# Hybrid block: attention and state-space groups, gated merge, convolutional feed-forward network

A Trainium2 kernel in Tile, and a series of changes to it. Each change is traced through the code, then its result is given.

The kernel works through eight groups; for each it multiplies units of weights with the normed input `hn`, convolves the state-space operands, runs attention and the scan, and leaves `yatt` and `yn` tiles for the merge and the feed-forward part. Weight units are loaded as `raw`, split into `hi` and `lo` halves by ScalarE and VectorE (half of the first unit is multiplied unsplit), and multiplied on TensorE so that three products, `hi` by high, `hi` by low and `lo` by high, add up, in PSUM alone or, after `mm_wide` and `mm_halves`, with a last addition on VectorE. Small per-group steps (`small_1`, `small_2`, `late_pb`) stand between the large products, so that their PSUM tiles in "ss" and "at" and their SBUF tiles in "yg" and "pair" rotate through a fixed number of slots. Semaphores are set from the recorded accesses, a tile waits for a slot of its tag, and `manual_schedule` blocks and `issue_after` edges fix order where the code asks for it.

## The inputs

The reference program's inputs, by name, type and shape:

~~~text
x: float32 [1, 256, 1024]
norm1_w: float32 [1, 1024]
w_in: float32 [1, 1024, 11296]
b_gate: float32 [1, 2048]
ssd_conv_w: float32 [1, 4, 4096]
ssd_conv_b: float32 [1, 4096]
ssd_dt_bias: float32 [1, 32]
ssd_a_log: float32 [1, 32]
ssd_d: float32 [1, 32]
ssd_norm_w: float32 [1, 2048]
w_ssd_proj: float32 [1, 2048, 1024]
w_att_proj: float32 [1, 1024, 1024]
w_out: float32 [1, 1024, 1024]
norm2_w: float32 [1, 1024]
w_ffn_up: float32 [1, 1024, 5632]
ffn_conv_w: float32 [1, 3, 2816]
ffn_conv_b: float32 [1, 2816]
w_ffn_down: float32 [1, 2816, 1024]
norm_f_w: float32 [1024]
~~~

## The kernel

This version passes the check below. Parts that the changes do not touch are left out, as marked.

~~~python
from contextlib import ExitStack
import numpy as np
import concourse.bass as bass
import concourse.tile as tile
from concourse import mybir
F32 = mybir.dt.float32
U16 = mybir.dt.uint16
F32R = mybir.dt.float32r
I32 = mybir.dt.int32
AF = mybir.ActivationFunctionType
ALU = mybir.AluOpType
PSUM = bass.MemoryType.PSUM
DRAM = bass.MemoryType.DRAM
PE_ONLY = {mybir.EngineType.PE}
IN_ORDER = {mybir.EngineType.PE, mybir.EngineType.Activation, mybir.EngineType.DVE}
P = 128
T = 256
D = 1024
KD = D // P
NG = 8
NH = 32
EPS = 1e-6
FH = 2816
NF = FH // P
C_N1, C_N2 = 0, 8
C_NW, C_D = 24, 40
C_CW, C_CB = 56, 184
C_FW, C_FB = 216, 282
C_DTB, C_AL = 304, 336
NPAR = 368
C_ID = 256
C_SEL = C_ID + P
C_MASK = C_SEL + NH
HEAD = [0] + [KD + 512 * k for k in (1, 2, 3, 4, 6, 8)]
WARM = 7
X_TURNED = (2, 4, 6)
BY_DRAM = (1, 6)
def block_kernel(tc, xtok_d, head_d, par_d, nf_d, con_d, rope_d, win_d, wgate_d, bg_d, watt_d, wssd_d, wout_d, wup_d, wdn_d, out_d):
    nc = tc.nc
    st = ExitStack()
    pool = lambda name, bufs=1, **kw: st.enter_context(tc.tile_pool(name=name, bufs=bufs, **kw))
    with st:
        const = pool("const")
# ... lines 44 to 48 left out
        ps_s = st_s.enter_context(tc.tile_pool(name="ps_s", bufs=1, space=PSUM))
        work = pool("work")
        par = const.tile([P, NPAR], F32, name="par")
        con = const.tile([P, C_MASK + 6 * P], F32, name="con")
        rope = const.tile([P, 2, T], F32, name="rope")
        head = const.tile([P, KD + 4 * D], F32, name="head")
# ... lines 55 to 62 left out
        ones = const.tile([P, P], F32, name="ones")
        nc.vector.memset(ones, 1.0)
        mhalf = const.tile([P, 2], F32, name="mhalf")
        nc.gpsimd.memset(mhalf, -0.5)
        one1 = const.tile([P, 1], F32, name="one1")
        nc.scalar.activation(one1, ones[:, 0:1], AF.Abs_reciprocal_sqrt)
        warm = ps_mm.tile([P, 2, T], F32, tag="mm", bufs=4, name="warm")
# ... lines 70 to 72 left out
        def flat(ap):
            return ap.rearrange("p a b -> p (a b)")
        def col(c):
            return par[:, c : c + 1]
        def new_pair(name):
            return pairs.tile([P, 2, T], F32R, tag="pair", bufs=32, name=name)
        def load_raw(src, nk=KD, cuts=((0, KD),)):
            raw = wpool.tile([P, 8, 256], F32, tag="raw", bufs=3, name="raw")
            for k0, k1 in cuts:
                k1 = min(k1, nk)
                nc.sync.dma_start(raw[:, k0:k1], src[:, k0:k1])
            return raw
        def split_high(raw, k0, n):
            hi = wpool.tile([P, 4, 256], F32R, tag="hi", bufs=4, name="hi")
            split_half.hi = nc.scalar.activation(hi[:, :n], raw[:, k0 : k0 + n], AF.Copy)
            return hi
        def split_half(raw, k0, n, hi=None):
            hi = hi or split_high(raw, k0, n)
            split_half.last_hi = split_half.hi_before
            split_half.hi_before = split_half.hi
            lo = wpool.tile([P, 4, 256], F32R, tag="lo", bufs=4, name="lo")
            split_half.lo = nc.vector.tensor_tensor(lo[:, :n], raw[:, k0 : k0 + n], hi[:, :n].bitcast(F32),
                                                    op=ALU.subtract)
            return hi, lo, n
        split_half.hi_before = None
        def split_unit(raw, nk=KD):
            return [split_half(raw, k0, min(4, nk - k0)) for k0 in range(0, nk, 4)]
# ... lines 100 to 110 left out
        DOWN = ((0, 2), (2, 6), (6, 10), (10, 14), (14, 18), (18, 22))
        seq += [(wdn_d[h, :, 2 * a : 2 * b], 2 * (b - a)) for h in range(2) for a, b in DOWN]
        raws, units = [], []
        def load_to(n):
            while len(raws) < min(n, len(seq)):
                raws.append(load_raw(*seq[len(raws)], cuts=((0, KD),) if raws else ((4, KD), (0, 4))))
        def next_unit():
            i = next_unit.i
            next_unit.i += 1
            load_to(i + 3)
            split_to(i + 2)
            return units[i]
        def split_to(n):
            while len(units) < min(n, len(seq)):
                i = len(units)
                units.append(split_unit(raws[i], seq[i][1]))
        next_unit.i = 0
        def mm_passes(ps, halves, act, passes, first=True, k0=0):
            tiles = [(w, kk) for *w, n in halves for kk in range(n)]
            jobs = [(w, x, k, m) for ws in passes for k in range(len(tiles)) for w, x in ws for m in range(2)]
            with tc.manual_schedule(engines=PE_ONLY):
                for i, (w, x, k, m) in enumerate(jobs):
                    wt, kk = tiles[k]
                    nc.tensor.matmul(ps[:, m, :], wt[w][:, kk, m * P : m * P + P], act[k0 + k][:, x, :],
                                     start=first and i == 0, stop=i == len(jobs) - 1)
        def mm_unit(ps, halves, act, first=True, last=True, k0=0, apart=False):
            tiles = [(hi, lo, kk) for hi, lo, n in halves for kk in range(n)]
            nk = len(tiles)
            km = [(k, m) for k in range(nk) for m in range(2)]
            if apart:
                km.sort(key=lambda x: x[1])
                ps = [p[:, 0, :] for p in ps]
            else:
                ps = [ps[:, m, :] for m in range(2)]
            with tc.manual_schedule(engines=PE_ONLY):
                for k, m in km:
                    hi, lo, kk = tiles[k]
                    xh, xl = act[k0 + k][:, 0, :], act[k0 + k][:, 1, :]
                    wh = hi[:, kk, m * P : m * P + P]
                    wl = lo[:, kk, m * P : m * P + P]
                    a = first and k == 0 and (m == 0 or apart)
                    z = last and k == nk - 1 and (m == 1 or apart)
                    nc.tensor.matmul(ps[m], wh, xh, start=a, stop=False)
                    nc.tensor.matmul(ps[m], wh, xl, start=False, stop=False)
                    nc.tensor.matmul(ps[m], wl, xh, start=False, stop=z)
        def mm_wide(ps, halves, act, k0=0, nk=KD):
            tiles = [(hi, lo, kk) for hi, lo, n in halves for kk in range(n)]
            with tc.manual_schedule(engines=PE_ONLY):
                for k, (hi, lo, kk) in enumerate(tiles, k0):
                    for m in range(2):
                        nc.tensor.matmul(flat(ps[m]), hi[:, kk, m * P : m * P + P], flat(act[k]), start=(k == 0),
                                         stop=False)
                for k, (hi, lo, kk) in enumerate(tiles, k0):
                    for m in range(2):
                        nc.tensor.matmul(ps[m][:, 1], lo[:, kk, m * P : m * P + P], act[k][:, 0, :], start=False,
                                         stop=(k == nk - 1))
        def mm_halves(ps, halves, act):
            tiles = [(hi, lo, kk) for hi, lo, n in halves for kk in range(n)]
            with tc.manual_schedule(engines=PE_ONLY):
                for m in range(2):
                    for k, (hi, lo, kk) in enumerate(tiles):
                        nc.tensor.matmul(flat(ps[m]), hi[:, kk, m * P : m * P + P], flat(act[k]), start=(k == 0),
                                         stop=False)
                    for k, (hi, lo, kk) in enumerate(tiles):
                        nc.tensor.matmul(ps[m][:, 1], lo[:, kk, m * P : m * P + P], act[k][:, 0, :], start=False,
                                         stop=(k == KD - 1))
        def joined(dst, ps):
            for m in range(2):
                nc.scalar.activation(dst[:, m], ps[m][:, 1], AF.Copy)
                nc.vector.tensor_tensor(dst[:, m], ps[m][:, 0], dst[:, m], op=ALU.add)
        def mm_tok(ps, halves, act, k0, nk, by_token=False, cs=(0, 1), cols=slice(0, 512), apart=False):
            kt = [(hi, lo, kk) for hi, lo, n in halves for kk in range(0, n, 2)]
            order = [(k, c) for k in range(len(kt)) for c in cs]
            if by_token:
                order.sort(key=lambda x: x[1])
            with tc.manual_schedule(engines=PE_ONLY):
                for k, c in order:
                    hi, lo, kk = kt[k]
                    wh, wl = (w[:, kk : kk + 2].rearrange("p a b -> p (a b)")[:, cols] for w in (hi, lo))
                    xh, xl = (act[k0 + k][:, i, c * P : c * P + P] for i in range(2))
                    o = ps[c].rearrange("p a b -> p (a b)")
                    o = o[:, 0 : cols.stop - cols.start] if apart else o[:, cols]
                    nc.tensor.matmul(o, xh, wh, start=(k == 0 if apart else k0 + k == 0), stop=False)
                    nc.tensor.matmul(o, xh, wl, start=False, stop=False)
                    nc.tensor.matmul(o, xl, wh, start=False, stop=(k0 + k == nk - 1))
        def mm_tile():
            return ps_mm.tile([P, 2, T], F32, tag="mm", bufs=4, name="mm")
        def split_pair(dst, src):
            nc.scalar.activation(dst[:, 0, :], src, AF.Copy)
            nc.vector.tensor_tensor(dst[:, 1, :], src, dst[:, 0, :].bitcast(F32), op=ALU.subtract)
        def rms_rstd(y, parts, inv_n, more=None):
            n = y.shape[1]
            v, h, a = (work.tile([P, 2], F32, tag=t, bufs=2, name=t)[:, 0:n] for t in ("rv", "rh", "ra"))
# ... lines 204 to 215 left out
        def rms_stat(sqs, inv_n):
            ps = ps_s.tile([P, 2, T], F32, tag="ss", bufs=2, name="stat")
# ... lines 218 to 223 left out
            y = work.tile([P, 2], F32, tag="ry", bufs=2, name="ry")
            v, a = (work.tile([P, 2], F32, tag=t, bufs=2, name=t) for t in ("rv", "ra"))
# ... lines 226 to 233 left out
        def rms_bcast(y):
            pb = ps_s.tile([P, 2, T], F32, tag="ss", bufs=2, name="pb")
            for c in range(2):
                nc.tensor.matmul(pb[:, 0, c * P : c * P + P], y[:, c : c + 1].to_broadcast([P, P]), ident,
                                 start=True, stop=True)
            return pb[:, 0, :]
        def scaled_pairs(name, srcs, ws):
            ps = [new_pair(name) for _ in srcs]
            for p, src, w in zip(ps, srcs, ws):
                nc.scalar.activation(p[:, 0, :], src, AF.Identity, scale=w)
            for p, src, w in zip(ps, srcs, ws):
                nc.vector.scalar_tensor_tensor(p[:, 1, :], src, w, p[:, 0, :].bitcast(F32), op0=ALU.mult,
                                               op1=ALU.subtract)
            return ps
        ssp_st = ExitStack()
        ssp = ssp_st.enter_context(tc.tile_pool(name="ssp", bufs=1))
        st_in = ExitStack()
        inp = st_in.enter_context(tc.tile_pool(name="inp", bufs=1))
        chan = head[:, KD:].rearrange("p (k two n) -> p k two n", k=KD, two=2)
        xk = [chan[:, k, 0] for k in range(KD)]
        vk = [chan[:, k, 1] for k in range(KD)]
        xw = inp.tile([P, KD, T], F32, name="xw")
        sq = inp.tile([P, KD, T], F32, name="sq")
        for a, b in zip(HEAD, HEAD[1:]):
            nc.sync.dma_start(head[:, a:b], head_d[P * a : P * b].rearrange("(p n) -> p n", p=P))
        nc.sync.dma_start(con[:, 0:C_MASK], con_d[:, 0:C_MASK])
# ... lines 260 to 264 left out
        eps = const.tile([P, 1], F32, name="eps")
        mh, root, rr, rstd1 = (work.tile([P, 2], F32, name=n) for n in ("n1mh", "n1r", "n1rr", "rstd1"))
        vt0 = ssp.tile([P, 2, T], F32, tag="vt", bufs=2, name="vt")
        ps_dt = ps_s.tile([P, 2, T], F32, tag="ss", bufs=2, name="ps_dt")
        hn = [new_pair("hn") for _ in range(KD)]
        dtp = inp.tile([P, T], F32, name="dtp")
        hnf = [sq[:, k] for k in range(KD)]
        with tc.manual_schedule(engines=IN_ORDER):
            nc.vector.memset(eps, EPS)
            psv = mm_tile()
            stat = ps_s.tile([P, 2, T], F32, tag="at", bufs=2, name="stat")
            def v_raw(k, c):
                nc.tensor.matmul(psv[:, c, :], xw[:, k, c * P : c * P + P], vk[k], start=(k == 0 and c == 0),
                                 stop=(k == KD - 1 and c == 1))
            def weigh(k):
                nc.vector.tensor_scalar(xw[:, k], xk[k], head[:, k : k + 1], None, op0=ALU.mult)
            def add(a, b):
                nc.vector.tensor_tensor(sq[:, a], sq[:, a], sq[:, b], op=ALU.add)
            def stats():
                for c in range(2):
                    nc.tensor.matmul(stat[:, 0, c : c + 1], sq[:, 0, c * P : c * P + P], ones[:, 0:1], start=(c == 0),
                                     stop=(c == 1))
            for k in range(4):
                nc.scalar.activation(sq[:, k], xk[k], AF.Square)
                weigh(k)
                if k:
                    add(0, k)
            for k in range(4, KD, 2):
                nc.scalar.activation(sq[:, k : k + 2], chan[:, k : k + 2, 0], AF.Square)
                weigh(k)
                weigh(k + 1)
                add(k, k + 1)
                add(0, k)
            for k in range(KD):
                if k == KD - 1:
                    stats()
                for c in range(2):
                    v_raw(k, c)
            nc.scalar.activation(root, stat[:, 0, 0:2], AF.Abs_reciprocal_sqrt, scale=1.0 / D, bias=eps)
            nc.vector.tensor_scalar(mh, stat[:, 0, 0:2], -0.5 / D, -0.5 * EPS, op0=ALU.mult, op1=ALU.add)
            nc.vector.tensor_tensor(rr, root, root, op=ALU.mult)
            nc.vector.tensor_tensor(rr, rr, mh, op=ALU.mult)
# ... lines 307 to 309 left out
            for k in range(KD):
                j = NH * (k % 4)
                nc.tensor.matmul(ps_dt[j : j + NH, 0, :], wdt[:, k], xw[:, k], start=(k < 4), stop=(k >= KD - 4))
            psbc = mm_tile()
            def normed(k):
                nc.vector.tensor_tensor(hnf[k], xw[:, k], rb1, op=ALU.mult)
            def high(k):
                return nc.scalar.activation(hn[k][:, 0, :], hnf[k], AF.Copy).ins
            def low(k):
                return nc.vector.tensor_tensor(hn[k][:, 1, :], hnf[k], hn[k][:, 0, :].bitcast(F32), op=ALU.subtract).ins
            for k in range(4):
                normed(k)
                for m in range(2):
                    nc.tensor.matmul(psbc[:, m], raws[0][:, k, m * P : m * P + P], hnf[k], start=(k == 0 and m == 0),
                                     stop=False)
            nc.scalar.activation(dtp, ps_dt[:, 0, :], AF.Copy)
            for k in range(4, KD):
# ... lines 327 to 331 left out
            ps_dt2 = ps_s.tile([P, 2, T], F32, tag="at", bufs=2, name="ps_dt2")
            for c in range(2):
                nc.tensor.matmul(ps_dt2[:, 0, c * NH : c * NH + NH], dtp[:, c * P : c * P + P], sel, start=True, stop=True)
            mm_passes(psbc, [half0], hn, ([(0, 0)], [(1, 0)], [(0, 1)]), first=False, k0=4)
            for c in range(2):
                nc.scalar.activation(vt0[:, c], psv[:, c], AF.Identity, scale=rstd1[:, c : c + 1])
# ... lines 338 to 348 left out
        def conv_silu(dst, src, cts):
            accs = [work.tile([P, T], F32, tag="cacc", bufs=4, name="cacc") for _ in range(2)]
            w = lambda m, j: col(C_CW + 4 * cts[m] + j)
            for m in range(2):
                nc.scalar.activation(accs[m], src[:, m], AF.Identity, bias=col(C_CB + cts[m]), scale=w(m, 3))
            for m in range(2):
                acc = accs[m]
                for s in (1, 2, 3):
                    nc.vector.scalar_tensor_tensor(acc[:, s:], src[:, m, : T - s], w(m, 3 - s), acc[:, s:],
                                                   op0=ALU.mult, op1=ALU.add)
                th = work.tile([P, T], F32, tag="tanh", bufs=2, name="th")
                nc.scalar.activation(th, acc, AF.Tanh)
                nc.vector.scalar_tensor_tensor(dst[:, m], th, 1.0, acc, op0=ALU.add, op1=ALU.mult)
        S = [dict() for _ in range(NG)]
        S[0]["vt"] = S[1]["vt"] = vt0
        yatt = [None] * 8
        yn = [None] * 16
        def u_bc(g):
            hv = next_unit()
            ps = mm_tile() if g else psbc
            if g:
                mm_unit(ps, hv, hn)
            bc = S[g]["bc"] = ssp.tile([P, 2, T], F32, tag="bc", bufs=1, name="bc")
            conv_silu(bc, ps, (16 + g, 24 + g))
        def u_x(g):
            hv = next_unit()
            xs = S[g]["xs"] = ssp.tile([P, 2, T], F32, tag="xs", bufs=2, name="xs")
            if g > 1:
                ps = [mm_tile(), mm_tile()]
                mm_halves(ps, hv, hn)
                joined(xs, ps)
                S[g]["x_ps"] = xs
                return
            ps = S[g]["x_ps"] = mm_tile()
            if g:
                mm_unit(ps, hv, hn)
            else:
                mm_passes(ps, hv, hn, ([(0, 0), (0, 1)], [(1, 0)]))
        def load_acs(g):
            acsB = S[g]["acsB"] = ssp.tile([P, 4, T], F32, tag="acsB", bufs=1, name="acsB")
            nc.gpsimd.dma_start(acsB, acsT_d[4 * g : 4 * g + 4, :].partition_broadcast(P))
        def u_qk(g):
            hv = next_unit()
            def conv_x():
                with tc.issue_after(split_half.lo.ins):
                    conv_silu(S[g]["xs"], S[g]["x_ps"], (2 * g, 2 * g + 1))
            if g < 2:
                conv_x()
            ps = [mm_tile(), mm_tile()]
            for i in range(2):
                mm_wide(ps, hv[i : i + 1], hn, k0=4 * i)
            raw = atp.tile([P, 2, T], F32, tag="qkraw", bufs=1, name="qkraw")
            for m in range(2):
                S[g]["qk_copy"] = nc.scalar.activation(raw[:, m], ps[m][:, 1], AF.Copy)
            for m in range(2):
                nc.vector.tensor_tensor(raw[:, m], ps[m][:, 0], raw[:, m], op=ALU.add)
            if g != 1:
                split_to(next_unit.i + 2)
            if g > 1:
                conv_x()
            S[g]["qk_raw"] = raw
        def turn_qk(g):
            raw = S[g]["qk_raw"]
            qk = S[g]["qk"] = atp.tile([P, 2, T], F32, tag="qk", bufs=2, name="qk")
            cosb = rope[:, 0:1, :].to_broadcast([P, 2, T])
            sn = atp.tile([P, 2, T], F32, tag="qksin", bufs=1, name="qksin")
            sinb = rope[:, 1:2, :].to_broadcast([P, 2, T])
            with tc.issue_after(split_half.lo.ins):
                nc.vector.tensor_tensor(qk, raw, cosb, op=ALU.mult)
                S[g]["qk_turn"] = nc.vector.tensor_tensor(sn, raw, sinb, op=ALU.mult)
            nc.gpsimd.dma_start(qk[48:80:2], sn[49:80:2], accum_op=ALU.add)
            nc.gpsimd.dma_start(qk[49:80:2], sn[48:80:2], accum_op=ALU.add)
        def u_v(g):
            hv = next_unit()
            ps = mm_tile()
            with tc.manual_schedule(engines=PE_ONLY):
                k = 0
                for hi, lo, n in hv:
                    for kk in range(n):
                        for c in range(2):
                            xh, xl = (hn[k][:, i, c * P : c * P + P] for i in range(2))
                            nc.tensor.matmul(ps[:, c, :], xh, hi[:, kk], start=(k == 0 and c == 0), stop=False)
                            nc.tensor.matmul(ps[:, c, :], xh, lo[:, kk], start=False, stop=False)
                            nc.tensor.matmul(ps[:, c, :], xl, hi[:, kk], start=False, stop=(k == KD - 1 and c == 1))
                        k += 1
            vt = S[g - 1]["vt"] = S[g]["vt"] = ssp.tile([P, 2, T], F32, tag="vt", bufs=2, name="vt")
            nc.scalar.activation(vt, ps, AF.Copy)
        def u_z(g, between=None):
            hv = next_unit()
            zt = S[g]["zt"] = ssp.tile([P, 2, T], F32, tag="zt", bufs=2, name="zt")
            if g < 2:
                ps = mm_tile()
                mm_unit(ps, hv[:1], hn, last=False)
                if between:
                    between()
                mm_unit(ps, hv[1:], hn, first=False, k0=4)
                S[g]["z_tanh"] = nc.scalar.activation(zt, ps, AF.Tanh, scale=0.5)
                nc.vector.scalar_tensor_tensor(flat(zt), flat(zt), 1.0, flat(ps), op0=ALU.add, op1=ALU.mult)
                return
            ps = [mm_tile(), ps_s.tile([P, 2, T], F32, tag="at", bufs=2, name="mm")]
            for i in range(2):
                mm_wide(ps, hv[i : i + 1], hn, k0=4 * i)
            zw = atp.tile([P, 2, T], F32, tag="zw", bufs=1, name="zw")
            for m in range(2):
                nc.scalar.activation(zt[:, m], ps[m][:, 1], AF.Copy)
            for m in range(2):
                nc.vector.tensor_tensor(zt[:, m], ps[m][:, 0], zt[:, m], op=ALU.add)
            S[g]["z_tanh"] = nc.scalar.activation(zw, zt, AF.Tanh, scale=0.5)
            nc.vector.scalar_tensor_tensor(flat(zt), flat(zw), 1.0, flat(zt), op0=ALU.add, op1=ALU.mult)
        def s_cb(g):
            bc = S[g]["bc"]
            pcb = ps_s.tile([P, 4, P], F32, tag="ss", bufs=2, name="pcb")
            nc.tensor.matmul(flat(pcb[:, 0:2]), bc[:, 0, 0:P], bc[:, 1, :], start=True, stop=True)
            nc.tensor.matmul(pcb[:, 2], bc[:, 0, P:T], bc[:, 1, P:T], start=True, stop=True)
            cb = ssp.tile([P, 3, P], F32, tag="cb", bufs=1, name="cb")
            nc.vector.tensor_tensor(cb, pcb[:, 0:3], mmask, op=ALU.mult)
            S[g]["cb"] = cb
        def s_mx(g, behind):
            acsB, cb = S[g]["acsB"], S[g]["cb"]
            mx = S[g]["mx"] = ssp.tile([P, 4, 3, P], F32, tag="mx", bufs=1, name="mx")
# ... lines 469 to 478 left out
        def s_xt(g):
            xs = S[g]["xs"]
            xt = S[g]["xt"] = ssp.tile([P, 2, 4, 64], F32, tag="xt", bufs=1, name="xt")
            dts = dt[:, :, 4 * g : 4 * g + 4][:, :, :, None].to_broadcast([P, 2, 4, 64])
            if g not in X_TURNED:
                pxt = ps_s.tile([P, 2, T], F32, tag="at", bufs=2, name="pxt")
# ... lines 485 to 490 left out
            turned = work.tile([P, 8, 2 * NH], F32, tag="dtw", name="turned")
# ... lines 492 to 504 left out
        def s_y(g):
            xs, xt, mx, zt = (S[g][n] for n in ("xs", "xt", "mx", "zt"))
            py = ps_s.tile([P, 2, T], F32, tag="ss", bufs=2, name="py")
# ... lines 508 to 515 left out
            yg = S[g]["yg"] = ssp.tile([P, 2, T], F32, tag="yg", bufs=2, name="yg")
# ... lines 517 to 522 left out
        def s_st(g):
            sqy = S[g]["sqy"]
            ry = S[g]["ry"] = rms_stat([sqy[:, 0]], 1.0 / 256)
            if BY_DRAM[0] <= g < BY_DRAM[1]:
                rd = dram.tile([P, 2], F32, tag="rd", bufs=2, name="rd")
# ... lines 528 to 530 left out
        def s_pb(g):
            by_dram = "rb" in S[g]
            rb = S[g]["rb"] if by_dram else rms_bcast(S[g]["ry"])
            yg = S[g]["yg"]
            for m in range(2):
                y = yg[:, m].rearrange("p (c t) -> p c t", c=2) if by_dram else yg[:, m]
                with tc.issue_after(S[g + 2]["qk_turn"].ins) if by_dram else ExitStack():
                    nc.vector.scalar_tensor_tensor(y, y, col(C_NW + 2 * g + m), rb, op0=ALU.mult, op1=ALU.mult)
                p = new_pair("yn")
                split_pair(p, yg[:, m])
                yn[2 * g + m] = p
        def a_s(g):
            qk = S[g]["qk"]
            S[g]["pr"] = []
            s_pss = [ps_s.tile([P, 4, P], F32, tag="at", bufs=2, name="s_ps") for _ in range(2)]
# ... lines 546 to 550 left out
            for j in range(2):
                s_ps = s_pss[j]
                pr = atp.tile([P, 3, P], F32, tag="pr", bufs=2, name="pr")
                sm = atp.tile([P, 8], F32, tag="sm", bufs=4, name="sm")
# ... lines 555 to 566 left out
            if g < NG - 1:
                S[g]["pt"] = [atp.tile([P, 3, P], F32, tag="pt", bufs=2, name="pt") for _ in range(2)]
# ... lines 569 to 573 left out
        def halves(t):
            return flat(t).bitcast(U16).rearrange("p (n two) -> p two n", two=2)
        def apart(t):
            return flat(t).bitcast(U16).rearrange("p (two n) -> p two n", two=2)
        def a_t(g):
# ... lines 579 to 584 left out
            for j in range(2):
                pt_ps = ps_s.tile([P, 4, P], F32, tag="at", bufs=2, name="pt_ps")
                for b in range(3):
                    nc.tensor.transpose(pt_ps[:, b], S[g]["pr"][j][:, b], ident)
                pt = atp.tile([P, 3, P], F32, tag="pt", bufs=2, name="pt")
                nc.scalar.activation(pt, pt_ps[:, 0:3], AF.Copy)
                S[g]["pt"].append(pt)
        def a_o(g):
            pts, vt = S[g]["pt"], S[g]["vt"]
            po = ps_s.tile([P, 2, T], F32, tag="ss", bufs=2, name="po")
            with tc.manual_schedule(engines=PE_ONLY):
                for c in range(2):
                    for j in range(2):
                        o = po[64 * j : 64 * j + 64, 0, :] if c == 0 else po[64 * j : 64 * j + 64, 0, P:T]
                        rhs = flat(pts[j][:, 0:2]) if c == 0 else pts[j][:, 2]
                        vc = (2 * (g % 2) + j) * 64
                        nc.tensor.matmul(o, vt[:, c, vc : vc + 64], rhs, start=(c == 0), stop=(c == 1))
            p = new_pair("yatt")
            split_pair(p, po[:, 0, :])
            yatt[g] = p
        dtw = work.tile([P, 8, 2 * NH], F32, tag="dtw", name="dtw")
        dt = const.tile([P, 2, NH], F32, name="dt")
        acs = const.tile([P, 2, NH], F32, name="acs")
        alm = const.tile([P, NH], F32, name="alm")
        acsT_d = dram.tile([NH, T], F32, name="acsT_d")
        acsT = work.tile([NH, T], F32, name="acsT")
        nega = work.tile([P, NH], F32, name="nega")
# ... lines 612 to 633 left out
        def dt_sums():
            ps_a = ps_s.tile([P, 2, T], F32, tag="ss", bufs=2, name="ps_a")
            nc.tensor.matmul(ps_a[:, 0, 0 : 2 * NH], tri, dtw[:, 3], start=True, stop=True)
            nc.tensor.matmul(ps_a[:, 0, 2 * NH : 3 * NH], ones, dtw[:, 3, 0:NH], start=True, stop=True)
            with tc.high_priority():
                nc.scalar.activation(flat(acs), ps_a[:, 0, 0 : 2 * NH], AF.Copy)
                nc.vector.tensor_tensor(alm, ps_a[:, 0, 2 * NH : 3 * NH], acs[:, 0, :], op=ALU.subtract)
        def dt_turn():
            ps_t = ps_s.tile([P, 2, T], F32, tag="ss", bufs=2, name="ps_t")
            for c in range(2):
                nc.tensor.transpose(ps_t[0:NH, 0, c * P : c * P + P], acs[:, c, :], ident)
            with tc.high_priority():
                nc.scalar.activation(acsT, ps_t[0:NH, 0, :], AF.Copy)
                nc.scalar.dma_start(acsT_d, acsT)
# ... lines 648 to 655 left out
        atp = st_at.enter_context(tc.tile_pool(name="atp", bufs=1))
# ... lines 657 to 671 left out
        def small_1(g):
            if 0 <= g - 1 < NG:
                s_y(g - 1)
                a_s(g - 1)
            if 0 <= g - 2:
                a_o(g - 2)
            if 2 < g < NG and "rb" not in S[g - 2]:
                s_pb(g - 2)
        def small_2(g):
            if g < NG:
                s_cb(g)
                if g:
                    s_mx(g, S[g]["qk_copy" if g == NG - 1 else "z_tanh"])
                if g not in X_TURNED:
                    s_xt(g)
            if 0 <= g - 1:
                s_st(g - 1)
                a_t(g - 1)
            if g == NG:
                s_pb(g - 2)
        def late_pb(g):
            if g >= 2 and "rb" in S[g - 2]:
                s_pb(g - 2)
        for g in range(NG):
# ... lines 696 to 717 left out
                load_acs(0)
                next(gate)
                next(gate)
                small_2(g)
                next(gate)
            elif g == NG - 1:
                u_z(g)
                turn_qk(g)
                small_2(g)
                u_v(g)
            elif g % 2:
                if g > 1:
                    u_v(g)
                u_z(g)
                small_2(g)
                turn_qk(g)
                late_pb(g)
            else:
                u_z(g)
                gate = u_gate(g // 2)
                next(gate)
                s_xt(g)
                next(gate)
                small_2(g)
                turn_qk(g)
                late_pb(g)
                next(gate)
                if g == 2:
                    s_pb(0)
                next(gate)
        small_1(NG)
        late_pb(NG - 1)
        pss = [mm_tile(), mm_tile()]
        mm_tok(pss, next_unit(), yn, 0, 16)
        small_2(NG)
        mm_tok(pss, next_unit(), yn, 4, 16)
        s_pb(NG - 1)
        a_o(NG - 1)
        mm_tok(pss, next_unit(), yn, 8, 16)
        mm_tok(pss, next_unit(), yn, 12, 16, by_token=True)
        st_at.close()
        ssp_st.close()
        late = pool("late")
        half = lambda t, h: t[:, 512 * h : 512 * h + 512]
        mt = late.tile([P, 2, D], F32, name="mt")
        def gated(dst, ps, c, j):
            nc.vector.scalar_tensor_tensor(dst, half(gates[:, c], j), 1.0, flat(ps[c]), op0=ALU.add, op1=ALU.mult)
        for h in range(2):
            if h:
                pss = [mm_tile(), mm_tile()]
                for k0 in (0, 4, 8, 12):
                    mm_tok(pss, next_unit(), yn, k0, 16, by_token=(k0 == 12))
            for c in range(2):
                gated(half(mt[:, c], h), pss, c, h)
        x2 = late.tile([P, 2, D], F32, name="x2")
        nc.scalar.dma_start(x2, xtok_d)
        nfb = late.tile([P, D], F32, name="nfb")
        nc.scalar.dma_start(nfb, nf_d.partition_broadcast(P))
        def turned(src, q):
            pst = ps_s.tile([P, 2, T], F32, tag="at", bufs=2, name="pst")
            for m in range(2):
                for c in range(2):
                    i = 2 * q + m
                    nc.tensor.transpose(pst[:, m, c * P : c * P + P], src[:, c, i * P : i * P + P], ident)
            return pst
        merged = []
        def turn_merged(h):
            for q in (2 * h, 2 * h + 1):
                pst = turned(mt, q)
                for m in range(2):
                    p = new_pair("merged")
                    split_pair(p, pst[:, m])
                    merged.append(p)
        for h in range(2):
            ps = [mm_tile(), mm_tile()]
            mm_tok(ps, next_unit(), yatt, 0, KD)
            if h:
                turn_merged(0)
            mm_tok(ps, next_unit(), yatt, 4, KD, by_token=True)
            for c in range(2):
                m = half(mt[:, c], h)
                t1 = late.tile([P, 512], F32, tag="t1", bufs=2, name="t1")
                gated(t1, ps, c, 2 + h)
                nc.vector.tensor_tensor(m, t1, m, op=ALU.add)
        ss2 = late.tile([P, 2, 2], F32, name="ss2")
        def square_sum(dst, src):
            junk = late.tile([P, 512], F32, tag="junk", bufs=2, name="junk")
            nc.scalar.activation(junk[:, : src.shape[1]], src, AF.Square, accum_out=dst)
        xw2 = [None] * KD
        def transposed(h):
            for q in (2 * h, 2 * h + 1):
                pst = turned(x2, q)
                xw2[2 * q : 2 * q + 2] = scaled_pairs("xw2", [pst[:, m] for m in range(2)],
                                                      [col(C_N2 + 2 * q + m) for m in range(2)])
        def add_x2(ps, h):
            for c in range(2):
                x = half(x2[:, c], h)
                nc.vector.scalar_tensor_tensor(x, ps[c].rearrange("p a b -> p (a b)"), 0.5, x, op0=ALU.mult, op1=ALU.add)
            for c in range(2):
                square_sum(ss2[:, c, h : h + 1], half(x2[:, c], h))
        pso = [[mm_tile(), ps_s.tile([P, 2, T], F32, tag="ss", bufs=2, name="mm")], [mm_tile(), mm_tile()]]
        mm_tok(pso[0], next_unit(), merged, 0, KD)
        turn_merged(1)
        mm_tok(pso[1], next_unit(), merged, 0, KD)
        mm_tok(pso[0], next_unit(), merged, 4, KD, by_token=True)
        add_x2(pso[0], 0)
        hv = next_unit()
        mm_tok(pso[1], hv, merged, 4, KD, cs=(0,))
        transposed(0)
        mm_tok(pso[1], hv, merged, 4, KD, cs=(1,))
        add_x2(pso[1], 1)
        rb2 = late.tile([P, 1, T], F32, name="rb2")
        act = []
        first = []
        for f in range(2):
            hv, ps = next_unit(), mm_tile()
            mm_unit(ps, hv[:1], xw2, last=False)
            first.append((hv, ps))
            if f == 0:
                transposed(1)
                ry = late.tile([P, 2], F32, name="ry2")
                rms_rstd(ry, ss2[:, :, 0], 1.0 / D, more=ss2[:, :, 1])
        up = None
        for f in range(NF):
            ab = work.tile([P, 2, T], F32, tag="ab", bufs=2, name="ab")
            if f < 2:
                hv, ps = first[f]
                mm_unit(ps, hv[1:], xw2, first=False, k0=4)
                if f == 0:
                    nc.scalar.activation(rb2[:, 0], rms_bcast(ry), AF.Copy)
                nc.vector.tensor_tensor(ab[:, 0], ps[:, 0], rb2[:, 0], op=ALU.mult)
                gb = ps[:, 1]
            else:
                if up is None:
                    st_s.close()
                    up = pool("up", space=PSUM)
                hv, ps = next_unit(), up.tile([P, 2, 2, T], F32, tag="up", bufs=2, name="up")
                mm_wide([ps[:, m] for m in range(2)], hv, xw2)
                nc.scalar.activation(ab, ps[:, :, 1], AF.Copy)
                nc.vector.tensor_tensor(ab, ps[:, :, 0], ab, op=ALU.add)
                nc.vector.tensor_tensor(ab[:, 0], ab[:, 0], rb2[:, 0], op=ALU.mult)
                gb = ab[:, 1]
            src = ab[:, 0]
            acc = work.tile([P, T], F32, tag="cacc", bufs=4, name="facc")
            th = work.tile([P, T], F32, tag="tanh", bufs=2, name="fth")
            w = lambda j: col(C_FW + 3 * f + j)
            nc.scalar.activation(acc, src, AF.Identity, bias=col(C_FB + f), scale=w(2))
            for s in (1, 2):
                nc.vector.scalar_tensor_tensor(acc[:, s:], src[:, : T - s], w(2 - s), acc[:, s:], op0=ALU.mult, op1=ALU.add)
            nc.scalar.activation(th, acc, AF.Silu)
            nc.vector.tensor_tensor(th, th, gb, op=ALU.mult)
            p = new_pair("act")
            split_pair(p, th)
            act.append(p)
        rstd3 = late.tile([P, 2], F32, name="rstd3")
        ss3 = late.tile([P, 2, 4], F32, name="ss3")
        fin = late.tile([P, 2, 4], F32, name="fin")
        xo = mt
        nc.scalar.activation(fin[:, 0, 3:4], th[:, 0:1], AF.Abs_reciprocal_sqrt, scale=0.0, bias=eps)
        def add_x3(ps, c, a, b):
            x = x2[:, c, a:b]
            nc.vector.scalar_tensor_tensor(x, ps, ry[:, c : c + 1], x, op0=ALU.mult, op1=ALU.add)
        def square3(c, i, a, b):
            square_sum(ss3[:, c, i : i + 1], x2[:, c, a:b])
        def weighed(eng, c, a, b):
            eng.tensor_tensor(xo[:, c, a:b], x2[:, c, a:b], nfb[:, a:b], op=ALU.mult)
        def mean3(c, i):
            m, part = fin[:, c, 0:1], ss3[:, c, i : i + 1]
            if i:
                nc.vector.scalar_tensor_tensor(m, part, 1.0 / D, m, op0=ALU.mult, op1=ALU.add)
            else:
                nc.vector.tensor_scalar(m, part, 1.0 / D, EPS, op0=ALU.mult, op1=ALU.add)
        def root3(c, i):
            nc.vector.tensor_scalar(fin[:, c, 1:2], fin[:, c, 0:1], -0.5, None, op0=ALU.mult)
            nc.scalar.activation(fin[:, c, 2:3], ss3[:, c, i : i + 1], AF.Abs_reciprocal_sqrt, scale=1.0 / D,
                                 bias=fin[:, c, 0:1])
        def rstd_3(c, i):
            mh, r, h = (fin[:, c, n : n + 1] for n in (1, 2, 3))
            nc.vector.scalar_tensor_tensor(h, ss3[:, c, i : i + 1], -0.5 / D, mh, op0=ALU.mult, op1=ALU.add)
            nc.vector.scalar_tensor_tensor(h, r, r, h, op0=ALU.mult, op1=ALU.mult)
            nc.vector.scalar_tensor_tensor(rstd3[:, c : c + 1], h, 1.5, r, op0=ALU.add, op1=ALU.mult)
        def finished(c, cuts):
            for i, (a, b) in enumerate(zip(cuts, cuts[1:])):
                x, r = xo[:, c, a:b], rstd3[:, c : c + 1]
                if i:
                    nc.vector.tensor_scalar(x, x, r, None, op0=ALU.mult)
                else:
                    nc.scalar.activation(x, x, AF.Identity, scale=r)
                (nc.sync if i or not c else nc.scalar).dma_start(out_d[:, c, a:b], x)
        ps = [mm_tile(), mm_tile()]
        for k0, _ in DOWN:
            hv = next_unit()
            if k0 == DOWN[-1][0]:
                mm_tok(ps, hv, act, k0, NF, by_token=True)
            else:
                mm_tok(ps, hv, act, k0, NF)
        for c in range(2):
            add_x3(flat(ps[c]), c, 0, 512)
            square3(c, 0, 0, 512)
            weighed(nc.gpsimd, c, 0, 512)
        ps = [mm_tile(), mm_tile()]
        for k0, _ in DOWN[:-2]:
            mm_tok(ps, next_unit(), act, k0, NF)
        ends = [(next_unit(), k0) for k0, _ in DOWN[-2:]]
        with tc.manual_schedule(engines=IN_ORDER):
            rest = mm_tile()
            for c in range(2):
                mm_tok(ps, ends[0][0], act, ends[0][1], NF, cs=(c,))
                hv, k0 = ends[1]
                if c == 0:
                    mm_tok(ps, hv, act, k0, NF, cs=(0,))
                else:
                    mm_tok(ps, hv, act, k0, NF, cs=(1,), cols=slice(0, 256))
                    mm_tok([None, rest], hv, act, k0, NF, cs=(1,), cols=slice(256, 512), apart=True)
# ... lines 932 to 937 left out
            rstd_3(0, 1)
            finished(0, (0, 512, 1024))
            add_x3(flat(ps[1])[:, 256:512], 1, 768, 1024)
            add_x3(flat(ps[1])[:, 0:256], 1, 512, 768)
            square3(1, 1, 512, 768)
            weighed(nc.vector, 1, 512, 768)
            mean3(1, 1)
            add_x3(rest[:, 0], 1, 768, 1024)
            square3(1, 2, 768, 1024)
            weighed(nc.vector, 1, 768, 1024)
            root3(1, 2)
            rstd_3(1, 2)
            finished(1, (0, 256, 640, 1024))
def _layout(i):
    f = {k: np.asarray(v) for k, v in i.items()}
    rows = lambda a: np.ascontiguousarray(a)
    vec = lambda a: a.reshape(-1, P).T
    cw = f["ssd_conv_w"][0]
    fw = f["ffn_conv_w"][0]
    par = np.concatenate(
        [
            vec(f["norm1_w"][0]), vec(f["norm2_w"][0]), np.zeros((P, 8), np.float32),
# ... lines 960 to 973 left out
    turn = np.r_[np.arange(16, 64), pairs, 64 + pairs, np.arange(80, P)]
    units = np.zeros((5, NG, 256), np.int64)
    for g in range(NG):
        units[0, g] = np.r_[ox + 2048 + g * P + a, ox + 3072 + g * P + a]
        units[1, g] = ox + 256 * g + b
# ... lines 979 to 982 left out
    def tiles(wm, cols):
        n = cols.shape[0]
        return rows(wm[:, cols.reshape(-1)].reshape(-1, P, n, 256).transpose(2, 1, 0, 3))
    def tiles512(wm):
        n = wm.shape[1] // 512
        return rows(wm.reshape(-1, P, n, 512).transpose(2, 1, 0, 3)).reshape(n, P, -1, 256)
# ... lines 989 to 999 left out
    con = np.concatenate([wdt, eye, np.tile(eye[:NH, :NH], (4, 1)), con.reshape(P, 6 * P)], axis=1)
# ... lines 1001 to 1024 left out
def kernel(**inputs):
# ... lines 1026 to 1029 left out
    for name, a in _layout(inputs):
        a = np.ascontiguousarray(a)
        arrays[f"in_{name}_dram"] = a
        args.append(nc.dram_tensor(f"in_{name}_dram", a.shape, mybir.dt.from_np(a.dtype), kind="ExternalInput").ap())
    args.append(nc.dram_tensor("out_0_dram", (P, 2, D), F32, kind="ExternalOutput").ap())
# ... lines 1035 to 1040 left out
~~~

## The check

Each version is built for the chip and then run in the instruction-level simulator with its race detector on. The run must end, and the outputs must be finite and agree with the reference within bounds. A version can fail by a data race (a PSUM bank conflict among them), a semaphore race, a deadlock, NaN or inf, wrong values, a read of memory that it has not written, or a refusal by the build. The simulator fills memory that was never written with NaN and refuses most reads of bytes that still belong to an earlier tile. Tile gives a tile its slot at its first write; tiles of one tag take their slots in the order in which the code first writes them, while other ready work may be reordered; a deadlock over slots is found when the kernel is built.

## Change 1, to the kernel above

~~~diff
--- before.py
+++ after.py
@@ -284,17 +284,11 @@
                 for c in range(2):
                     nc.tensor.matmul(stat[:, 0, c : c + 1], sq[:, 0, c * P : c * P + P], ones[:, 0:1], start=(c == 0),
                                      stop=(c == 1))
-            for k in range(4):
+            for k in range(KD):
                 nc.scalar.activation(sq[:, k], xk[k], AF.Square)
                 weigh(k)
                 if k:
                     add(0, k)
-            for k in range(4, KD, 2):
-                nc.scalar.activation(sq[:, k : k + 2], chan[:, k : k + 2, 0], AF.Square)
-                weigh(k)
-                weigh(k + 1)
-                add(k, k + 1)
-                add(0, k)
             for k in range(KD):
                 if k == KD - 1:
                     stats()
@@ -392,7 +386,8 @@
             def conv_x():
                 with tc.issue_after(split_half.lo.ins):
                     conv_silu(S[g]["xs"], S[g]["x_ps"], (2 * g, 2 * g + 1))
-            if g < 2:
+            early = g < 2 or g == NG - 1
+            if early:
                 conv_x()
             ps = [mm_tile(), mm_tile()]
             for i in range(2):
@@ -404,7 +399,7 @@
                 nc.vector.tensor_tensor(raw[:, m], ps[m][:, 0], raw[:, m], op=ALU.add)
             if g != 1:
                 split_to(next_unit.i + 2)
-            if g > 1:
+            if not early:
                 conv_x()
             S[g]["qk_raw"] = raw
         def turn_qk(g):
@@ -724,6 +719,7 @@
                 u_z(g)
                 turn_qk(g)
                 small_2(g)
+                late_pb(g)
                 u_v(g)
             elif g % 2:
                 if g > 1:
@@ -746,7 +742,6 @@
                     s_pb(0)
                 next(gate)
         small_1(NG)
-        late_pb(NG - 1)
         pss = [mm_tile(), mm_tile()]
         mm_tok(pss, next_unit(), yn, 0, 16)
         small_2(NG)
~~~

The change squares and adds all eight `sq` tiles singly, runs the last group's `conv_x()` before its `u_qk` matmuls, and moves the last `late_pb` ahead of `u_v(g)`. Two things are to be checked: whether `sq[:, 0]`, `S[7]["xs"]` and `S[5]["yg"]` each get their updates exactly once, and whether `S[5]["rb"]` and `S[7]["qk_turn"]` are set when the moved `late_pb` runs.

The loop over `range(KD)` writes each `sq[:, k]` once from `xk[k]` and calls `add(0, k)` for 1 to 7; the loop over pairs is gone. `sq[:, 0]` is then the sum of eight squares, and `stats()` reads it in the following loop at `k == KD - 1`. In `u_qk` the two conditions are now `early` and `not early`, so exactly one `conv_x()` runs per group; for 7 it runs before the matmuls, on the `xs` that `u_x(7)` joined. `s_pb(5)` is reached from one call only, since the one after `small_1(NG)` is removed, so `yg` of 5 is scaled once.

`s_st(5)`, in `small_2(6)`, takes the branch `BY_DRAM[0] <= g < BY_DRAM[1]` one turn earlier, so `rb` of group 5 is there. `turn_qk(7)` sets `S[7]["qk_turn"]` two lines before `late_pb(g)`. The call needs no "ss" tile. Its two pairs follow 24 others and make 26 of 32, and it releases group 5's `yg` before `s_y(7)` is traced.

Verdict: it passes the check.

Result: the version passed the check.

## Change 2, to the kernel above

~~~diff
--- before.py
+++ after.py
@@ -830,8 +830,8 @@
         act = []
         first = []
         for f in range(2):
-            hv, ps = next_unit(), mm_tile()
-            mm_unit(ps, hv[:1], xw2, last=False)
+            hv, ps = next_unit(), [mm_tile(), mm_tile()]
+            mm_wide(ps, hv[:1], xw2)
             first.append((hv, ps))
             if f == 0:
                 transposed(1)
@@ -842,11 +842,10 @@
             ab = work.tile([P, 2, T], F32, tag="ab", bufs=2, name="ab")
             if f < 2:
                 hv, ps = first[f]
-                mm_unit(ps, hv[1:], xw2, first=False, k0=4)
+                mm_wide(ps, hv[1:], xw2, k0=4)
                 if f == 0:
                     nc.scalar.activation(rb2[:, 0], rms_bcast(ry), AF.Copy)
-                nc.vector.tensor_tensor(ab[:, 0], ps[:, 0], rb2[:, 0], op=ALU.mult)
-                gb = ps[:, 1]
+                joined(ab, ps)
             else:
                 if up is None:
                     st_s.close()
@@ -855,9 +854,8 @@
                 mm_wide([ps[:, m] for m in range(2)], hv, xw2)
                 nc.scalar.activation(ab, ps[:, :, 1], AF.Copy)
                 nc.vector.tensor_tensor(ab, ps[:, :, 0], ab, op=ALU.add)
-                nc.vector.tensor_tensor(ab[:, 0], ab[:, 0], rb2[:, 0], op=ALU.mult)
-                gb = ab[:, 1]
-            src = ab[:, 0]
+            nc.vector.tensor_tensor(ab[:, 0], ab[:, 0], rb2[:, 0], op=ALU.mult)
+            src, gb = ab[:, 0], ab[:, 1]
             acc = work.tile([P, T], F32, tag="cacc", bufs=4, name="facc")
             th = work.tile([P, T], F32, tag="tanh", bufs=2, name="fth")
             w = lambda j: col(C_FW + 3 * f + j)
@@ -947,7 +945,7 @@
             weighed(nc.vector, 1, 768, 1024)
             root3(1, 2)
             rstd_3(1, 2)
-            finished(1, (0, 256, 640, 1024))
+            finished(1, (0, 384, 1024))
 def _layout(i):
     f = {k: np.asarray(v) for k, v in i.items()}
     rows = lambda a: np.ascontiguousarray(a)
~~~

The change computes the first two up-projection units with `mm_wide` into two `mm` tiles each, joins them into `ab`, and makes the last `finished` cut in two pieces. Two things are to be checked: whether the four `mm` slots suffice while both units stay open, and whether the two `mm_wide` calls per unit form one complete accumulation in each bank, started once.

`pso` holds three "mm" tiles and one "ss" tile; both `add_x2` calls are traced before the loop and read them out. The loop then opens two "mm" tiles for `f == 0` and two for `f == 1`, which is all four. Between there and the joins, `transposed(1)` uses "at" and `rms_bcast` uses "ss", so no fifth "mm" tile is asked for. `joined(ab, ps)` frees two per unit; from `f == 2` on the products go to "up", and the next `mm_tile()` comes with the down projection.

Each tile is 2 KiB, one bank. `hv[:1]` gives `k` 0 to 3, with `start` true only at `k == 0`; by the PSUM page of the Trainium skill that clears the bits of this bank, and later matmuls add. `hv[1:]` with `k0=4` gives 4 to 7, without a start, and stops at 7. `transposed(1)` has set `xw2[4]` to `xw2[7]` by then. Half 0 holds the high products and half 1 both cross terms; `joined` adds them, and `ab[:, 0]` is scaled by `rb2`. The cuts 0, 384, 1024 cover every column.

Verdict: it passes the check.

Result: the version passed the check.

## Change 3, on top of change 1

~~~diff
--- before.py
+++ after.py
@@ -31,7 +31,7 @@
 C_ID = 256
 C_SEL = C_ID + P
 C_MASK = C_SEL + NH
-HEAD = [0] + [KD + 512 * k for k in (1, 2, 3, 4, 6, 8)]
+HEAD = [0] + [KD + 512 * k for k in range(1, KD + 1)]
 WARM = 7
 X_TURNED = (2, 4, 6)
 BY_DRAM = (1, 6)
@@ -359,10 +359,17 @@
         yn = [None] * 16
         def u_bc(g):
             hv = next_unit()
-            ps = mm_tile() if g else psbc
-            if g:
+            bc = S[g]["bc"] = ssp.tile([P, 2, T], F32, tag="bc", bufs=1, name="bc")
+            if g > 1:
+                ps = [mm_tile(), mm_tile()]
+                mm_halves(ps, hv, hn)
+                joined(bc, ps)
+                ps = bc
+            elif g:
+                ps = mm_tile()
                 mm_unit(ps, hv, hn)
-            bc = S[g]["bc"] = ssp.tile([P, 2, T], F32, tag="bc", bufs=1, name="bc")
+            else:
+                ps = psbc
             conv_silu(bc, ps, (16 + g, 24 + g))
         def u_x(g):
             hv = next_unit()
@@ -719,7 +726,6 @@
                 u_z(g)
                 turn_qk(g)
                 small_2(g)
-                late_pb(g)
                 u_v(g)
             elif g % 2:
                 if g > 1:
@@ -745,6 +751,7 @@
         pss = [mm_tile(), mm_tile()]
         mm_tok(pss, next_unit(), yn, 0, 16)
         small_2(NG)
+        late_pb(NG - 1)
         mm_tok(pss, next_unit(), yn, 4, 16)
         s_pb(NG - 1)
         a_o(NG - 1)
~~~

The change loads `head` in eight equal channel steps, computes `u_bc` for `g > 1` by `mm_halves` and `joined`, and moves the last `late_pb` behind `small_2(NG)`. Two things are to be checked: whether `conv_silu` may run in place on `bc`, and whether `s_pb(5)` can release `yg` for `s_y(7)` with `ss` and `pair` tiles first written in code order.

`conv_silu` forms both `accs` from `src` first. For each `m` its three taps read `src[:, m]` into `acc`, and only then is `dst[:, m]` written. With `ps = bc` each half is fully read before it is replaced, so the convolution may run in place.

"yg" has two slots, taken by `s_y(5)` and `s_y(6)`. `s_y(7)`, in `small_1(NG)`, needs one of them. Group 5's is held until `split_pair(p, yg[:, m])` of `s_pb(5)`, which now comes behind `small_2(NG)`. Its two "pair" tiles must be first written after those of `s_pb(6)`, called inside `small_2(NG)`. `s_pb(6)` has no `rb`, since `BY_DRAM` stops before 6, and takes `pb` from "ss". There the order is `py` of 7, `po` of 6, `stat` of `s_st(7)`, `pb`.

`stat` needs `S[7]["sqy"]`, the squares for group 7's norm, hence `yg` of 7. So `yg` of 7 waits for `s_pb(5)`, its pairs for `s_pb(6)`, `pb` for `stat`, and `stat` for `yg` of 7. Group 6's slot also needs `s_pb(6)`. No "yg" slot can be granted.

Verdict: it deadlocks.

Result: the version deadlocked.

~~~text
DeadlockException: Deadlock detected!
Tile yg_3748 (needed by I-3749, InstTensorScalarPtr from kernel.py::521) is waiting for a slot of tag 'yg' (without tag= or offset=, a tile's tag is its name) of pool 'ssp' (bufs=2); all of that tag's slots are held by yg_2981, yg_3442.
Tile hi_3937 (needed by I-3938, InstActivation from kernel.py::87) is waiting for a slot of tag 'hi' (without tag= or offset=, a tile's tag is its name) of pool 'w' (bufs=4); all of that tag's slots are held by hi_3795, hi_3799, hi_3878, hi_3882.
Tile raw_4019 (needed by I-4020, InstDMACopy from kernel.py::83) is waiting for a slot of tag 'raw' (without tag= or offset=, a tile's tag is its name) of pool 'w' (bufs=3); all of that tag's slots are held by raw_3876, raw_3935, raw_3972.
[cut]
~~~

## Change 4, to the kernel above

~~~diff
--- before.py
+++ after.py
@@ -284,7 +284,7 @@
                 for c in range(2):
                     nc.tensor.matmul(stat[:, 0, c : c + 1], sq[:, 0, c * P : c * P + P], ones[:, 0:1], start=(c == 0),
                                      stop=(c == 1))
-            for k in range(4):
+            for k in range(KD):
                 nc.scalar.activation(sq[:, k], xk[k], AF.Square)
                 weigh(k)
                 if k:
~~~

The change extends the first loop of squares from four channel tiles to all `KD`, and leaves the following loop over pairs from 4 on as it was. Two things are to be checked: whether repeated writes of `xw[:, k]` leave the value that `v_raw` needs, and whether `sq[:, 0]` contains the square of each channel tile exactly once when `stats()` reads it.

`weigh(k)` writes `xw[:, k]` as `xk[k]` times `head[:, k : k + 1]`. It does not read `xw`, so running it twice for 4 to 7 stores the same product again. `v_raw` is called in the loop after both, so it reads the right values.

The first loop now squares all eight tiles and calls `add(0, k)` for 1 to 7, so `sq[:, 0]` already holds the whole sum. The loop `for k in range(4, KD, 2)` then squares tiles 4 and 5 afresh into `sq[:, k : k + 2]`, does `add(k, k + 1)` and `add(0, k)`, and does the same for 6 and 7. Tiles 0 to 3 are counted once and tiles 4 to 7 twice: twelve squares in place of eight. `stats()` sums this over partitions, and `root` and `mh` take it with `1.0 / D` and `-0.5 / D` unchanged. With channels of equal size the mean is 1.5 times too large and the scale about 0.82 of what it should be. `rstd1` scales `vt0` by it, so the first norm, and what follows it, is wrong.

Verdict: it gives wrong values.

Result: the version gave wrong values.

~~~text
output 0 (1, 256, 1024): relative error 3.701e-01 (under 2e-2 is asked for); farthest at (0, 240, 452): 8.503451347351074 for -7.429414749145508
~~~

## Change 5, to the kernel above

~~~diff
--- before.py
+++ after.py
@@ -284,7 +284,7 @@
                 for c in range(2):
                     nc.tensor.matmul(stat[:, 0, c : c + 1], sq[:, 0, c * P : c * P + P], ones[:, 0:1], start=(c == 0),
                                      stop=(c == 1))
-            for k in range(4):
+            for k in range(KD):
                 nc.scalar.activation(sq[:, k], xk[k], AF.Square)
                 weigh(k)
                 if k:
@@ -392,7 +392,8 @@
             def conv_x():
                 with tc.issue_after(split_half.lo.ins):
                     conv_silu(S[g]["xs"], S[g]["x_ps"], (2 * g, 2 * g + 1))
-            if g < 2:
+            early = g < 2 or g == NG - 1
+            if early:
                 conv_x()
             ps = [mm_tile(), mm_tile()]
             for i in range(2):
~~~

The change extends the first loop of squares to all `KD` tiles and lets `u_qk` call its first `conv_x()` also for `g == NG - 1`; the loop over pairs and the later `if g > 1` stay. Two things are to be checked: whether `sq[:, 0]` sums each tile's square exactly once, and whether `S[7]["xs"]` goes through `conv_silu` exactly once.

After the first loop `sq[:, 0]` holds the squares of all eight tiles, since `add(0, k)` runs for 1 to 7. The loop `for k in range(4, KD, 2)` stays. It rewrites `sq[:, 4]` to `sq[:, 7]` from `chan`, joins them in pairs by `add(k, k + 1)` and adds both pairs to `sq[:, 0]`. Tiles 4 to 7 count twice, twelve squares for eight, and `stats()` hands that sum to `root` and `mh` with `1.0 / D` and `-0.5 / D`. The first norm is too small. This fault is met first, because it lies before the group loop.

In `u_qk`, `early` is true for 0, 1 and 7, and the later test is `g > 1`. Groups 0 to 6 call `conv_x()` once; group 7 calls it at both places. There `S[g]["x_ps"]` is `xs` itself, so the second `conv_silu` takes the already convolved and gated `xs` as its source and overwrites it. That is a second fault, confined to group 7. Neither stops the build; both reach the output as wrong values.

Verdict: it gives wrong values.

Result: the version gave wrong values.

~~~text
output 0 (1, 256, 1024): relative error 5.700e-01 (under 2e-2 is asked for); farthest at (0, 169, 889): 9.742033958435059 for -13.507540702819824
~~~

## Change 6, on top of change 1

~~~diff
--- before.py
+++ after.py
@@ -31,7 +31,7 @@
 C_ID = 256
 C_SEL = C_ID + P
 C_MASK = C_SEL + NH
-HEAD = [0] + [KD + 512 * k for k in (1, 2, 3, 4, 6, 8)]
+HEAD = [0] + [KD + 512 * k for k in range(1, KD + 1)]
 WARM = 7
 X_TURNED = (2, 4, 6)
 BY_DRAM = (1, 6)
@@ -719,7 +719,6 @@
                 u_z(g)
                 turn_qk(g)
                 small_2(g)
-                late_pb(g)
                 u_v(g)
             elif g % 2:
                 if g > 1:
@@ -745,6 +744,7 @@
         pss = [mm_tile(), mm_tile()]
         mm_tok(pss, next_unit(), yn, 0, 16)
         small_2(NG)
+        late_pb(NG - 1)
         mm_tok(pss, next_unit(), yn, 4, 16)
         s_pb(NG - 1)
         a_o(NG - 1)
~~~

The change loads `head` in one piece per channel tile and moves the last `late_pb` from before `u_v(g)` to after `small_2(NG)`. Two things are to be checked: whether `s_pb(5)` can release `yg` for `s_y(7)` when `ss` and `pair` tiles are first written in code order, and whether the packing of `head_d` follows the new `HEAD`.

`s_y(5)` and `s_y(6)` hold both "yg" slots when `small_1(NG)` traces `s_y(7)`. Group 5's slot comes back only after `s_pb(5)`, whose `split_pair(p, yg[:, m])` reads it while writing two "pair" tiles. With the call behind `small_2(NG)`, those tiles follow the two of `s_pb(6)` in the order of first writes. `s_pb(6)` is outside `BY_DRAM`, so it needs `pb` in "ss", and `pb` follows `py` of 7, `po` of 6 and the `stat` of `s_st(7)`.

That `stat` is fed by `S[7]["sqy"]`, the squares for the norm of group 7's `yg`. The chain runs from `yg` of 7 to the pairs of `s_pb(5)`, to those of `s_pb(6)`, to `pb`, to `stat`, and back to `yg` of 7. The second slot, group 6's, is released by `s_pb(6)` and is stuck in the same chain.

`HEAD` now has nine entries, and the load loop reads eight pieces `head_d[P * a : P * b]` that together span all columns. How they are packed concerns only values in a run, and the circle over slots stops the build before one.

Verdict: it deadlocks.

Result: the version deadlocked.

~~~text
DeadlockException: Deadlock detected!
Tile yg_3814 (needed by I-3815, InstTensorScalarPtr from kernel.py::514) is waiting for a slot of tag 'yg' (without tag= or offset=, a tile's tag is its name) of pool 'ssp' (bufs=2); all of that tag's slots are held by yg_3036, yg_3508.
Tile hi_4003 (needed by I-4004, InstActivation from kernel.py::87) is waiting for a slot of tag 'hi' (without tag= or offset=, a tile's tag is its name) of pool 'w' (bufs=4); all of that tag's slots are held by hi_3861, hi_3865, hi_3944, hi_3948.
Tile raw_4085 (needed by I-4086, InstDMACopy from kernel.py::83) is waiting for a slot of tag 'raw' (without tag= or offset=, a tile's tag is its name) of pool 'w' (bufs=3); all of that tag's slots are held by raw_3942, raw_4001, raw_4038.
[cut]
~~~

## Change 7, on top of change 1

This one passes the check and is taken as given; a later change starts from it.

~~~diff
--- before.py
+++ after.py
@@ -31,7 +31,7 @@
 C_ID = 256
 C_SEL = C_ID + P
 C_MASK = C_SEL + NH
-HEAD = [0] + [KD + 512 * k for k in (1, 2, 3, 4, 6, 8)]
+HEAD = [0] + [KD + 512 * k for k in range(1, KD + 1)]
 WARM = 7
 X_TURNED = (2, 4, 6)
 BY_DRAM = (1, 6)
~~~

## Change 8, on top of change 1

~~~diff
--- before.py
+++ after.py
@@ -359,10 +359,17 @@
         yn = [None] * 16
         def u_bc(g):
             hv = next_unit()
-            ps = mm_tile() if g else psbc
-            if g:
+            bc = S[g]["bc"] = ssp.tile([P, 2, T], F32, tag="bc", bufs=1, name="bc")
+            if g > 1:
+                ps = [mm_tile(), mm_tile()]
+                mm_halves(ps, hv, hn)
+                joined(bc, ps)
+                ps = bc
+            elif g:
+                ps = mm_tile()
                 mm_unit(ps, hv, hn)
-            bc = S[g]["bc"] = ssp.tile([P, 2, T], F32, tag="bc", bufs=1, name="bc")
+            else:
+                ps = psbc
             conv_silu(bc, ps, (16 + g, 24 + g))
         def u_x(g):
             hv = next_unit()
~~~

For `g > 1` the change has `u_bc` multiply with `mm_halves` into two `mm` tiles, write their sum to `bc` by `joined`, and convolve `bc` in place. Two things are to be checked: whether the single `bc` slot is released by its readers of the previous group before `joined` writes, and whether each half of `bc` is fully read before `conv_silu` overwrites it.

"bc" has `bufs=1`, and the first write for `g > 1` is now the ScalarE copy `nc.scalar.activation(dst[:, m], ps[m][:, 1], AF.Copy)` in `joined`. It waits until group g − 1's tile is released. The last printed reader of that tile is `s_cb(g - 1)`, called by `small_2(g - 1)`: two matmuls into `pcb`, an "ss" tile. They ask for no "mm" slot and no new `bc`, so the two "mm" tiles that wait in `joined` cannot hold them up. When they finish the slot passes on, and `joined` then frees both "mm" tiles.

`joined` adds `ps[m][:, 0]`, the high products, to the cross terms of `ps[m][:, 1]`, so `bc` holds the full product before `conv_silu(bc, bc, ...)`. There both `accs` are formed first. For each `m`, taps 1 to 3 read `src[:, m, : T - s]` and write only `acc`; the tanh reads `acc`; the last instruction writes `dst[:, m]`. No later instruction reads that half as `src`, and half 1 is untouched while half 0 is written.

Verdict: it passes the check.

Result: the version passed the check.

## Change 9, on top of change 7

~~~diff
--- before.py
+++ after.py
@@ -399,7 +399,7 @@
                 nc.vector.tensor_tensor(raw[:, m], ps[m][:, 0], raw[:, m], op=ALU.add)
             if g != 1:
                 split_to(next_unit.i + 2)
-            if not early:
+            if g > 1:
                 conv_x()
             S[g]["qk_raw"] = raw
         def turn_qk(g):
~~~

The change replaces the condition `not early` on the second `conv_x()` in `u_qk` by `g > 1`, and leaves the first call under `early`. Two things are to be checked: whether each group's `S[g]["xs"]` goes through `conv_silu` exactly once, and whether every `conv_x()` for `g > 1` reads `xs` only after `joined` has written it.

In the version it starts from, `early` is true for 0, 1 and `NG - 1`, and guards the first `conv_x()`. With `if g > 1` on the second, groups 0 and 1 run the first only, groups 2 to 6 the second only, and group 7 runs both. For `g > 1`, `u_x` sets `S[g]["x_ps"] = xs`, so `conv_silu` has the same tile as source and destination. The first run replaces the projection by its convolved and gated form. The second run takes that form through the four taps, the bias `col(C_CB + cts[m])` and the tanh gate once more, and stores it in `xs`.

The order against `joined` is right at both calls. `conv_x()` looks up `S[g]["x_ps"]`, so `u_x(g)` has been traced by then, and its reads of `xs` overlap the writes of `joined` and wait for them. The edge to `split_half.lo` only delays the VectorE part. So no read comes too early, but `s_xt(7)` and `s_y(7)` work on an input convolved twice, and group 7's share of the output is wrong.

Verdict: it gives wrong values.

Result: the version gave wrong values.

~~~text
output 0 (1, 256, 1024): relative error 4.488e-01 (under 2e-2 is asked for); farthest at (0, 218, 316): 22.561145782470703 for 1.2458373308181763
~~~
